# A change to a kernel

A Trainium2 kernel in Tile. Each change is traced through the code before it is run; then its result is given, and at the end why.

## The inputs

From the reference program:

~~~python
D_MODEL = 1024
BATCH = 1
SEQ = 2048
DEPTH = 1
GLA_HEADS = 4
GLA_DK = 64
GLA_DV = 128
GLA_QK_WIDTH = GLA_HEADS * GLA_DK
GLA_WIDTH = GLA_HEADS * GLA_DV
GATE_RANK = 16
GATE_NORMALIZER = 16.0
CHUNK = 64
CONV_WIDTH = D_MODEL // 2
CONV_GROUPS = 8
CONV_K = 3
MIX_WIDTH = GLA_WIDTH + CONV_WIDTH
D_FF = int(math.ceil(8 * D_MODEL / 3 / 256) * 256)
NORM_EPS = 1e-6
COL_Q = GLA_QK_WIDTH
COL_K = GLA_QK_WIDTH
COL_V = GLA_WIDTH
COL_G = GLA_WIDTH
COL_A = GATE_RANK
COL_CB = CONV_WIDTH
COL_CC = CONV_WIDTH
COL_CH = CONV_WIDTH
IN_COLS = COL_Q + COL_K + COL_V + COL_G + COL_A + COL_CB + COL_CC + COL_CH
kernel_name = "hymba_gla_shortconv_block"
_drawn_inputs = setup_inputs
def setup_inputs(seed: int = 0) -> dict:
    key = jax.random.key(seed)
    ks = jax.random.split(key, 16)
    f32 = jnp.float32
    n = lambda k, shape, scale: (jax.random.normal(k, shape, f32) * scale)
    return {
        "x": n(ks[0], (BATCH, SEQ, D_MODEL), 1.0),
        "norm1_g": 1.0 + n(ks[1], (DEPTH, D_MODEL), 0.02),
        "w_in": n(ks[2], (DEPTH, D_MODEL, IN_COLS), D_MODEL ** -0.5),
        "w_gate_up": n(ks[3], (DEPTH, GATE_RANK, GLA_QK_WIDTH), GATE_RANK ** -0.5),
        "b_gate": n(ks[4], (DEPTH, GLA_QK_WIDTH), 0.01),
        "gla_norm_g": 1.0 + n(ks[5], (DEPTH, GLA_DV), 0.02),
        "conv_w": n(ks[6], (DEPTH, CONV_K, CONV_WIDTH), CONV_K ** -0.5),
        "w_out": n(ks[7], (DEPTH, MIX_WIDTH, D_MODEL), MIX_WIDTH ** -0.5),
        "norm2_g": 1.0 + n(ks[8], (DEPTH, D_MODEL), 0.02),
        "w_ffn_gate": n(ks[9], (DEPTH, D_MODEL, D_FF), D_MODEL ** -0.5),
        "w_ffn_up": n(ks[10], (DEPTH, D_MODEL, D_FF), D_MODEL ** -0.5),
        "w_ffn_down": n(ks[11], (DEPTH, D_FF, D_MODEL), D_FF ** -0.5),
        "norm_f_g": 1.0 + n(ks[12], (D_MODEL,), 0.02),
    }
def setup_inputs(seed=0):
    import zlib
    import numpy as np
    out = dict(_drawn_inputs(seed))
    spreads = {}
    factors = {'b_gate': 8.0, 'gla_norm_g': 6.834, 'norm2_g': 4.98, 'norm_f_g': 2.887}
    for name, (base, spread) in spreads.items():
        noise = np.random.default_rng([zlib.crc32(name.encode()), seed]).standard_normal(out[name].shape)
        drawn = base * np.exp(spread * noise) if base else spread * noise
        out[name] = __import__('jax').numpy.asarray(drawn.astype(out[name].dtype))
    for name, factor in factors.items():
        out[name] = (out[name] * factor).astype(out[name].dtype)
    return out
~~~

## The kernel

This version passes the check below.

~~~python
from contextlib import ExitStack
from itertools import chain
import concourse.bass as bass
import concourse.tile as tile
from concourse import mybir
from concourse._compat import with_exitstack
from concourse.masks import make_identity
F32 = mybir.dt.float32
F32R = mybir.dt.float32r
U32 = mybir.dt.uint32
AF = mybir.ActivationFunctionType
ALU = mybir.AluOpType
PSUM = bass.MemoryType.PSUM
DRAM = bass.MemoryType.DRAM
P = 128
D = 1024
SEQ = 2048
PB = 512
NB = SEQ // PB
KD = D // P
PT = PB // P
HEADS = 4
DFF = 2816
NF = DFF // P
GROUPS = (0, 2, 5, 8)
LAST_GROUP = GROUPS[-1]
EPS = 1e-6
PRODUCTS = [
    ("A11", "B11"), ("S2", "T2"), ("S1", "T1"), ("S3", "T3"),
    ("A12", "B21"), ("A22", "T4"), ("S4", "B22"),
]
C_G1, C_G2, C_GF, C_BG, C_GN, C_CW = 0, 8, 16, 24, 26, 27
N_SMALL = 39
@with_exitstack
def tile_hymba_block(ctx, tc, x, xt, win, wa, wgu, wout, wffn, wdown, wdown_first, small, out):
    nc = tc.nc
    act, dve, pool, pe = nc.scalar, nc.vector, nc.gpsimd, nc.tensor
    def pool_of(name, bufs, **kw):
        return ctx.enter_context(tc.tile_pool(name=name, bufs=bufs, **kw))
    const = pool_of("const", 1)
    opp = pool_of("opp", 28)
    rawp = pool_of("rawp", 2)
    wqp = pool_of("wqp", 4)
    tp = pool_of("tp", 9)
    bx = pool_of("bx", 11)
    tiny = pool_of("tiny", 2)
    ps = pool_of("ps", 8, space=PSUM)
    dram = pool_of("dram", 1, space=DRAM)
    ident = const.tile([P, P], F32, name="ident")
    make_identity(nc, ident)
    ones = const.tile([P, P], F32, name="ones")
    dve.memset(ones[:], 1.0)
    mask = const.tile([P, 2, P], F32, name="mask")
    dve.memset(mask[:], 1.0)
    pool.affine_select(
        out=mask[:], in_=mask[:], compare_op=ALU.is_ge, fill=0.0, base=0,
        pattern=[[0, 2], [1, P]], channel_multiplier=-1,
    )
    one_t = ones[:, 0:1]
    sml = const.tile([P, N_SMALL], F32, name="sml")
    nc.sync.dma_start(sml[:], small)
    wgu_sb = const.tile([P, 256], F32, name="wgu_sb")
    wa_sb = const.tile([P, KD, 32], F32, name="wa_sb")
    scores = const.tile([P, HEADS, P], F32, name="scores")
    dve.memset(scores[:], 0.0)
    carry = const.tile([P, HEADS, P], F32, name="carry")
    dve.memset(carry[:], 0.0)
    state = [const.tile([P, P], F32, name=f"state{i}") for i in range(2)]
    halo = const.tile([P, 4, 2], F32, name="halo")
    dve.memset(halo[:], 0.0)
    def scratch(name, n):
        return [
            [dram.tile([P, PB], F32, name=f"{name}{b}_{i}") for i in range(n)] for b in range(NB)
        ]
    s_kq, s_d, s_v, s_g = scratch("sk", 4), scratch("sd", 2), scratch("sv", 4), scratch("sg", 4)
    s_mix, s_x1 = scratch("sm", 4), scratch("sx", KD)
    s_act = [
        [
            {
                n: dram.tile([P, PB], F32, name=f"sa{half}_{m}_{n}")
                for n in ("B11", "B12", "B21", "B22", "T1", "T2", "T3", "T4")
            }
            for m in range(NF // 2)
        ]
        for half in range(2)
    ]
    s_gla = [dram.tile([P, HEADS, PB], F32, name=f"sgla{b}") for b in range(NB)]
    s_rb = [dram.tile([P, PB], F32, name=f"srb{b}") for b in range(NB)]
    def col(c):
        return sml[:, c : c + 1]
    def bank(name="mm"):
        return ps.tile([P, PB], F32, name=name, tag="mm")
    def tt(name):
        return tp.tile([P, PB], F32, name=name, tag="t")
    def bt(name, shape=(P, PB)):
        return bx.tile(list(shape), F32, name=name, tag="b")
    def load(dst, src):
        return nc.sync.dma_start(dst, src)
    def store(dst, src):
        nc.scalar.dma_start(dst, src)
    last_hi, marks = [], [None]
    def split(src, hi, lo):
        last_hi[:] = [act.activation(hi, src, AF.Copy)]
        return dve.tensor_tensor(lo, src, hi.bitcast(F32), ALU.subtract)
    def rsqrt(y, v, l, y0):
        act.activation(l, v, AF.Ln)
        act.activation(y0, l, AF.Exp, scale=-0.5)
        dve.tensor_tensor(l, y0, y0, ALU.mult)
        dve.scalar_tensor_tensor(l, l, -0.5, v, ALU.mult, ALU.mult)
        dve.scalar_tensor_tensor(y, l, 1.5, y0, ALU.add, ALU.mult)
    def column_rstd(ssq, n):
        tot = bank("tot")
        pe.matmul(tot[:], ones[:], ssq[:], start=True, stop=True)
        finish_rstd(ssq, tot, n)
        return ssq
    def finish_rstd(v, tot, n):
        l, y0 = bt("l"), bt("y0")
        dve.tensor_scalar(v[:], tot[:], 1.0 / n, EPS, ALU.mult, ALU.add)
        rsqrt(v[:], v[:], l[:], y0[:])
    background = []
    pace = [0]
    def step():
        while background:
            try:
                next(background[0])
                return
            except StopIteration:
                background.pop(0)
    def tick():
        pace[0] += 1
        if pace[0] % 2 == 0:
            step()
    def drain_background(until=lambda: False):
        while background and not until():
            step()
    def split_op(src):
        o = opp.tile([P, 2, PB], F32R, name="op", tag="op")
        split(src, o[:, 0, :], o[:, 1, :])
        return o
    def no_operands():
        return {b: [] for _, b in PRODUCTS}
    def build(quad, ops, split_first=False):
        def put(n, src):
            ops[n].append(split_op(src[:]))
        def finish(k, t1, b12):
            b22 = quad(k + 4, 1)
            pool.tensor_tensor(t1[:], b22[:], t1[:], ALU.subtract)
            put("T2", t1)
            pool.tensor_tensor(b12[:], b22[:], b12[:], ALU.subtract)
            put("T3", b12)
            b21 = quad(k + 4, 0)
            put("B21", b21)
            pool.tensor_tensor(t1[:], t1[:], b21[:], ALU.subtract)
            put("T4", t1)
            put("B22", b22)
        if split_first:
            t1, b12 = [], []
            for k in range(4):
                t1.append(quad(k, 0))
                put("B11", t1[k])
            for k in range(4):
                b12.append(quad(k, 1))
                pool.tensor_tensor(t1[k][:], b12[k][:], t1[k][:], ALU.subtract)
                put("T1", t1[k])
            for k in range(4):
                finish(k, t1[k], b12[k])
            return
        for k in range(4):
            b11, b12 = quad(k, 0), quad(k, 1)
            t1 = bt("t1")
            put("B11", b11)
            pool.tensor_tensor(t1[:], b12[:], b11[:], ALU.subtract)
            put("T1", t1)
            finish(k, t1, b12)
    def build_first(quad, w, later):
        ops = {b: [] for _, b in PRODUCTS}
        h, o = {}, {}
        quarters = ("A11", "A12"), ("A21", "A22")
        los = []
        for j in range(2):
            for r in range(2):
                o[r, j] = bank()
            for k in range(KD):
                with ExitStack() as stack:
                    if len(los) > 1:
                        stack.enter_context(tc.issue_after(los[-2].ins))
                    h[k, j] = quad(k, j)
                x = opp.tile([P, 2, PB], F32R, name="op", tag="op")
                los.append(split(h[k, j][:], x[:, 0, :], x[:, 1, :]))
                if (j, k) == (0, 3):
                    rbs[1] = column_rstd(later, D)
                name = ("B11", "B12")[j] if k < 4 else ("B21", "B22")[j]
                ops.setdefault(name, []).append(x)
                c = slice(k % 4 * P, (k % 4 + 1) * P)
                for r in range(2):
                    q = w[quarters[r][k // 4]]
                    pe.matmul(o[r, j][:], q[:, 0, c], x[:, 0, :], start=k == 0, stop=False)
                    pe.matmul(o[r, j][:], q[:, 0, c], x[:, 1, :], start=False, stop=False)
                    pe.matmul(o[r, j][:], q[:, 1, c], x[:, 0, :], start=False, stop=k == KD - 1)
        for k in range(4):
            t1 = bt("t1")
            b11, b12, b21, b22 = h[k, 0], h[k, 1], h[k + 4, 0], h[k + 4, 1]
            for n, y, a, b in (
                ("T1", t1, b12, b11), ("T2", t1, b22, t1), ("T3", b12, b22, b12), ("T4", t1, t1, b21)
            ):
                pool.tensor_tensor(y[:], a[:], b[:], ALU.subtract)
                ops[n].append(split_op(y[:]))
        return ops, [(r, j, o[r, j], True) for j in range(2) for r in range(2)]
    def weight_quarter(src):
        n = src.shape[-1]
        h = wqp.tile([P, 2, PB], F32R, name="wq", tag="wq")[:, :, 0:n]
        split(src, h[:, 0, :], h[:, 1, :])
        return h
    def raw_weights(src):
        n = src.shape[-1]
        raw = rawp.tile([P, 4 * PB], F32, name="raw", tag="raw")[:, 0 : 4 * n]
        raw = raw.rearrange("p (a n) -> p a n", a=4)
        load(raw, src)
        return raw
    def unit_weights(src):
        raw = raw_weights(src)
        n = src.shape[-1]
        a11, a12, a22, a21 = [raw[:, i, :] for i in range(4)]
        s1 = rawp.tile([P, PB], F32, name="s1", tag="s1", bufs=1)[:, 0:n]
        w = {"A11": weight_quarter(a11)}
        pool.tensor_tensor(s1, a21, a22, ALU.add)
        pool.tensor_tensor(a21, a11, a21, ALU.subtract)
        pool.tensor_tensor(a11, s1, a11, ALU.subtract)
        w["S2"] = weight_quarter(a11)
        w["S1"] = weight_quarter(s1)
        w["S3"] = weight_quarter(a21)
        w["A12"] = weight_quarter(a12)
        w["A22"] = weight_quarter(a22)
        pool.tensor_tensor(a12, a12, a11, ALU.subtract)
        w["S4"] = weight_quarter(a12)
        return w
    def product_step(o, w, op, k, first):
        n = len(op)
        c = slice(k * P, (k + 1) * P)
        wh, wl = w[:, 0, c], w[:, 1, c]
        xh, xl = op[k][:, 0, :], op[k][:, 1, :]
        pe.matmul(o[:], wh, xh, start=first and k == 0, stop=False, skip_group_check=True)
        pe.matmul(o[:], wh, xl, start=False, stop=False, skip_group_check=True)
        return pe.matmul(o[:], wl, xh, start=False, stop=k == n - 1, skip_group_check=True)
    def unit(src, ops, wide=()):
        w = unit_weights(src)
        o = [None] * 7
        def mul(i, bank_of=None):
            if i in wide:
                return
            o[i] = bank() if bank_of is None else o[bank_of]
            n, m = PRODUCTS[i]
            for k in range(len(ops[m])):
                product_step(o[i], w[n], ops[m], k, bank_of is None)
            tick()
        for i in wide:
            o[i] = bank()
        for k in range(4 if wide else 0):
            for i in wide:
                n, m = PRODUCTS[i]
                product_step(o[i], w[n], ops[m], k, True)
            step()
        mul(0)
        p1 = tt("p1")
        act.activation(p1[:], o[0][:], AF.Copy)
        mul(1)
        u2 = tt("u2")
        marks.append(dve.tensor_tensor(u2[:], o[1][:], p1[:], ALU.add))
        mul(2)
        if wide:
            mul(3)
            dve.tensor_tensor(p1[:], u2[:], o[3][:], ALU.add)
        else:
            mul(3, 1)
            dve.tensor_tensor(p1[:], o[1][:], p1[:], ALU.add)
        c22 = tt("c22")
        dve.tensor_tensor(c22[:], o[2][:], p1[:], ALU.add)
        if wide:
            dve.tensor_tensor(u2[:], u2[:], o[2][:], ALU.add)
            mul(4)
            c11 = tt("c11")
            act.activation(c11[:], o[0][:], AF.Copy)
            dve.tensor_tensor(c11[:], o[4][:], c11[:], ALU.add)
        else:
            mul(4, 0)
            c11 = o[0]
        mul(5)
        dve.tensor_tensor(p1[:], p1[:], o[5][:], ALU.subtract)
        mul(6, None if wide else 2)
        dve.tensor_tensor(u2[:], u2[:], o[6 if wide else 2][:], ALU.add)
        return [(0, 0, c11, not wide), (1, 1, c22, False), (1, 0, p1, False), (0, 1, u2, False)]
    def settled(c, in_psum):
        if not in_psum:
            return c
        s = tt("c11")
        act.activation(s[:], c[:], AF.Copy)
        return s
    last_silu = []
    def silu(c, in_psum):
        s = tt("sg") if in_psum else c
        last_silu[:] = [act.activation(s[:], c[:], AF.Silu)]
        return s
    rbs = {}
    def row_stats(b):
        ssq = tiny.tile([P, PT, 2], F32, name="ssq", tag="ssq")
        for t in range(PT):
            for e in range(2):
                xn = bt("xn")
                r0 = b * PB + t * P
                load(xn[:], x[r0 : r0 + P, e * PB : (e + 1) * PB])
                act.activation(xn[:], xn[:], AF.Square, accum_out=ssq[:, t, e : e + 1])
            yield
        v, l, y0 = [tiny.tile([P, PT], F32, name=n, tag=n) for n in ("msq", "rl", "ry")]
        dve.tensor_tensor(v[:], ssq[:, :, 0], ssq[:, :, 1], ALU.add)
        dve.tensor_scalar(v[:], v[:], 1.0 / D, EPS, ALU.mult, ALU.add)
        rsqrt(v[:], v[:], l[:], y0[:])
        rb_ps = bank("rb_ps")
        for t in range(PT):
            rep = tiny.tile([P, P], F32, name="rep", tag="rep")
            dve.tensor_copy(rep[:], v[:, t : t + 1].to_broadcast([P, P]))
            pe.transpose(rb_ps[:, t * P : (t + 1) * P], rep[:], ident[:])
        rb = bt("rb2")
        act.activation(rb[:], rb_ps[:], AF.Copy)
        store(s_rb[b][:], rb[:])
    raws, first_weights, last_load = {}, {}, []
    def first_stats():
        for j in range(2):
            for k in range(KD):
                h = bt("h") if j else tt("h")
                raws[j, k] = h
                last_load[:] = [load(h[:], xt[j, :, k, :])]
            if j == 0:
                raw = raw_weights(win[0])
        ssq = [tiny.tile([P, PB], F32, name="rb2", tag="rb") for _ in range(2)]
        for j in range(2):
            for k in range(KD):
                if k == 0:
                    act.activation(ssq[j][:], raws[j, k][:], AF.Square)
                else:
                    q = opp.tile([P, 2, PB], F32, name="q", tag="op")
                    act.activation(q[:, 0, :], raws[j, k][:], AF.Square)
                    add = pool if j else dve
                    add.tensor_tensor(ssq[j][:], ssq[j][:], q[:, 0, :], ALU.add)
            if j == 0:
                rbs[0] = column_rstd(ssq[0], D)
                for n, i in (("A11", 0), ("A21", 3), ("A12", 1), ("A22", 2)):
                    first_weights[n] = weight_quarter(raw[:, i, :])
        return ssq[1]
    def scaled(src, g, rb, h=None):
        if h is None:
            h = bt("h")
            load(h[:], src)
        dve.scalar_tensor_tensor(h[:], h[:], g, rb[:], ALU.mult, ALU.mult)
        return h
    def build_h(half, later):
        a = [bank("a_ps") for _ in range(2)]
        for j in range(2):
            b = 2 * half + j
            if half:
                rbs[b] = tiny.tile([P, PB], F32, name="rb2", tag="rb")
                load(rbs[b][:], s_rb[b][:])
        def quad(k, j):
            h = scaled(
                xt[2 * half + j, :, k, :], col(C_G1 + k), rbs[2 * half + j],
                raws.get((2 * half + j, k)),
            )
            p0 = 32 * (k % 4)
            pe.matmul(
                a[j][p0 : p0 + 32, :], wa_sb[:, k, :], h[:], start=k < 4, stop=k >= 4,
                tile_position=(0, p0), skip_group_check=True,
            )
            return h
        first = None
        if half == 0:
            ops, first = build_first(quad, first_weights, later)
        else:
            ops = no_operands()
            build(quad, ops)
        a_sb = [bt("a_sb") for _ in range(2)]
        for j in range(2):
            act.activation(a_sb[j][:], a[j][:], AF.Copy)
            background.append(forget_gate(2 * half + j, a_sb[j]))
        return ops, first
    def forget_gate(b, a_sb):
        em, dn, el = [
            tiny.tile([P, 2, PT], F32, name=n, tag=n, bufs=4) for n in ("em", "dn", "el")
        ]
        for i in range(2):
            z = bank("z")
            pe.matmul(z[:], wgu_sb[:, i * P : (i + 1) * P], a_sb[:], start=True, stop=True)
            bg = col(C_BG + i)
            t1, t2 = bt("g1"), bt("g2")
            act.activation(t1[:], z[:], AF.Abs, bias=bg)
            dve.tensor_scalar(t2[:], z[:], bg, 0.0, ALU.add, ALU.min)
            act.activation(t1[:], t1[:], AF.Exp, scale=-1.0)
            act.activation(t1[:], t1[:], AF.Ln, bias=one_t)
            dve.tensor_tensor(t2[:], t2[:], t1[:], ALU.subtract)
            for t in range(PT):
                s = slice(t * P, (t + 1) * P)
                dve.tensor_tensor_scan(t1[:, s], ones[:], t2[:, s], 0.0, ALU.mult, ALU.add)
            bs = t1.rearrange("p (a b) -> p a b", b=P)
            dd = t2.rearrange("p (a b) -> p a b", b=P)
            act.activation(em[:, i, :], bs[:, :, 63], AF.Exp, scale=1.0 / 16.0)
            dve.tensor_tensor(dd, bs, bs[:, :, 63:64].to_broadcast([P, PT, P]), ALU.subtract)
            act.activation(el[:, i, :], dd[:, :, P - 1], AF.Exp, scale=1.0 / 16.0)
            dve.tensor_tensor(dn[:, i, :], em[:, i, :], el[:, i, :], ALU.mult)
            store(s_d[b][i][:], t2[:])
            yield
        decays[b] = em, dn, el
    def in_proj(half, ops, first):
        def units():
            for u in range(12):
                with ExitStack() as stack:
                    if half == 0 and u == 1:
                        stack.enter_context(tc.issue_after(last_load[0].ins))
                    yield first if u == 0 and first else unit(win[u], ops)
        units = units()
        for dst, i0 in ((s_kq, 0), (s_kq, 2), (s_v, 0), (s_v, 2)):
            for r, j, c, p in next(units):
                store(dst[2 * half + j][i0 + r][:], settled(c, p)[:])
        for i0 in (0, 2):
            for r, j, c, p in next(units):
                store(s_g[2 * half + j][i0 + r][:], silu(c, p)[:])
        background.append(gla_half(half))
        for i0 in (0, 2):
            cc = {(r, j): settled(c, p) for r, j, c, p in next(units)}
            ch = {(r, j): c for r, j, c, _ in next(units)}
            for r in range(2):
                i = i0 + r
                for j in range(2):
                    s = tp.tile([P, PB + 2], F32, name="u", tag="t")
                    dve.tensor_tensor(s[:, 2:], ch[r, j][:], cc[r, j][:], ALU.mult)
                    dve.tensor_copy(s[:, 0:2], halo[:, i, :])
                    dve.tensor_copy(halo[:, i, :], s[:, PB : PB + 2])
                    y = cc[r, j]
                    dve.tensor_scalar(y[:], s[:, 0:PB], col(C_CW + i), None, ALU.mult)
                    for n in (1, 2):
                        dve.scalar_tensor_tensor(
                            y[:], s[:, n : n + PB], col(C_CW + 4 * n + i), y[:], ALU.mult, ALU.add
                        )
            for r, j, c, _ in next(units):
                y = cc[r, j]
                dve.tensor_tensor(y[:], c[:], y[:], ALU.mult)
                store(s_mix[2 * half + j][i0 + r][:], y[:])
    def gla_half(half):
        chunks = [(b, t) for b in (2 * half, 2 * half + 1) for t in range(PT)]
        with tc.issue_after(last_silu[0].ins):
            tables = act.preload_act_table_set("natural_log_exp_and_others")
        with tc.issue_after(tables.ins):
            nxt = gla_load(*chunks[0])
        for n, (b, t) in enumerate(chunks):
            cur = nxt
            s = gla_scores(b, t, *cur)
            yield
            if n + 1 < len(chunks):
                nxt = gla_load(*chunks[n + 1])
            o = gla_outputs(b, t, *s)
            yield
            gla_finish(b, t, *o)
            done.add((b, t))
            yield
    decays = {}
    done = set()
    def gla_load(b, t):
        s = slice(t * P, (t + 1) * P)
        kq, e, vt, g = [bt(n, (P, 4, P)) for n in ("kq", "ee", "vt", "gt")]
        for dst, src in ((kq, s_kq[b]), (e[:, 2:4, :], s_d[b]), (vt, s_v[b]), (g, s_g[b])):
            for i, r in enumerate(src):
                load(dst[:, i, :], r[:, s])
        act.activation(e[:, 0:2, :], e[:, 2:4, :], AF.Exp, scale=-1.0 / 16.0)
        act.activation(e[:, 2:4, :], e[:, 2:4, :], AF.Exp, scale=1.0 / 16.0)
        dve.tensor_tensor(kq[:, 0:2, :], kq[:, 0:2, :], e[:, 0:2, :], ALU.mult)
        dve.scalar_tensor_tensor(
            kq[:, 2:4, :], kq[:, 2:4, :], 0.125, e[:, 2:4, :], ALU.mult, ALU.mult
        )
        return kq, e, vt, g
    def gla_scores(b, t, kq, kt, v, g):
        sc = [ps.tile([P, 2, P], F32, name="sc", tag="mm") for _ in range(2)]
        for i in range(2):
            for e in range(2):
                r = slice(64 * e, 64 * e + 64)
                pe.matmul(sc[e][:, i, :], kq[r, i, :], kq[r, 2 + i, :], start=True, stop=True)
        smv = scores.rearrange("p (i e) c -> p e i c", e=2)
        for e in range(2):
            dve.copy_predicated(smv[:, e], mask[:].bitcast(U32), sc[e][:])
        kt_ps = ps.tile([P, 2, P], F32, name="kt_ps", tag="mm")
        for i in range(2):
            pe.transpose(kt_ps[:, i, :], kq[:, i, :], ident[:])
        v_ps = ps.tile([P, HEADS, P], F32, name="v_ps", tag="mm")
        for h in range(HEADS):
            pe.transpose(v_ps[:, h, :], v[:, h, :], ident[:])
        act.activation(kt[:, 0:2, :], kt_ps[:], AF.Copy)
        act.activation(v[:], v_ps[:], AF.Copy)
        if b or t:
            em = decays[b][0]
            for h in range(HEADS):
                i, r = h // 2, slice(64 * (h % 2), 64 * (h % 2) + 64)
                act.activation(carry[r, h, :], state[i][r, :], AF.Copy, scale=em[r, i, t : t + 1])
        return kq, kt, v, g
    def gla_outputs(b, t, kq, kt, v, g):
        first = b == 0 and t == 0
        _, dn, el = decays[b]
        o = ps.tile([P, HEADS, P], F32, name="o_ps", tag="mm")
        for h in range(HEADS):
            pe.matmul(o[:, h, :], scores[:, h, :], v[:, h, :], start=True, stop=first)
            if not first:
                pe.matmul(o[:, h, :], kq[:, 2 + h // 2, :], carry[:, h, :], start=False, stop=True)
        if b < NB - 1 or t < PT - 1:
            kv = ps.tile([P, 2, P], F32, name="kv", tag="mm")
            for i in range(2):
                for e in range(2):
                    pe.matmul(
                        kv[64 * e : 64 * e + 64, i, :], kt[:, i, 64 * e : 64 * e + 64],
                        v[:, 2 * i + e, :], start=True, stop=True,
                    )
            for i in range(2):
                last = el[:, i, t : t + 1]
                if first:
                    dve.tensor_scalar(state[i][:], kv[:, i, :], last, None, ALU.mult)
                else:
                    kvs = tiny.tile([P, P], F32, name="kvs", tag="kvs")
                    dve.tensor_scalar(kvs[:], kv[:, i, :], last, None, ALU.mult)
                    dve.scalar_tensor_tensor(
                        state[i][:], state[i][:], dn[:, i, t : t + 1], kvs[:], ALU.mult, ALU.add
                    )
        ssq, l, y0 = [tiny.tile([P, HEADS], F32, name=n, tag=n) for n in ("hsq", "hl", "hy")]
        sq = tiny.tile([P, P], F32, name="sq", tag="rep")
        for h in range(HEADS):
            act.activation(sq[:], o[:, h, :], AF.Square, accum_out=ssq[:, h : h + 1])
        dve.tensor_scalar(ssq[:], ssq[:], 1.0 / P, EPS, ALU.mult, ALU.add)
        rsqrt(ssq[:], ssq[:], l[:], y0[:])
        osb = bt("osb", (P, HEADS, P))
        rs = ssq[:].rearrange("p (h c) -> p h c", c=1).to_broadcast([P, HEADS, P])
        dve.tensor_tensor(osb[:], o[:], rs, ALU.mult)
        return osb, g
    def gla_finish(b, t, osb, g):
        ot = ps.tile([P, HEADS, P], F32, name="ot", tag="mm")
        for h in range(HEADS):
            pe.transpose(ot[:, h, :], osb[:, h, :], ident[:])
        dve.scalar_tensor_tensor(osb[:], ot[:], col(C_GN), g[:], ALU.mult, ALU.mult)
        store(s_gla[b][:, :, t * P : (t + 1) * P], osb[:])
    def plain_weights(src, n):
        raw = rawp.tile([P, 4, PB], F32, name="raw", tag="raw")
        load(raw[:, 0:n, :], src)
        for i in range(n):
            h = weight_quarter(raw[:, i, :])
            for k in range(4):
                yield h[:, 0, k * P : (k + 1) * P], h[:, 1, k * P : (k + 1) * P]
    def sum_squares(ssq, y, first):
        if first:
            act.activation(ssq[:], y, AF.Square)
        else:
            q = tt("q")
            act.activation(q[:], y, AF.Square)
            pool.tensor_tensor(ssq[:], ssq[:], q[:], ALU.add)
    def build_mix(half):
        ops = []
        for k in range(KD):
            pair = []
            for j in range(2):
                b = 2 * half + j
                m = bt("m")
                load(m[:], s_gla[b][:, k, :] if k < HEADS else s_mix[b][k - HEADS][:])
                pair.append(split_op(m[:]))
            ops.append(pair)
        return ops
    def rb_later(ssq, b):
        for _ in range(4):
            yield
        rb = column_rstd(ssq, D)
        store(s_rb[b][:], rb[:])
        yield
    def out_proj(half, ops):
        ssq = [tiny.tile([P, PB], F32, name=f"ssx{j}", tag=f"ssx{j}", bufs=1) for j in range(2)]
        ws = chain.from_iterable(plain_weights(wout[u], 4) for u in range(4))
        for d0 in range(0, KD, 2):
            o = {(e, j): bank() for e in range(2) for j in range(2)}
            for k in range(KD):
                for e in range(2):
                    wh, wl = next(ws)
                    for j in range(2):
                        m = ops[k][j]
                        pe.matmul(o[e, j][:], wh, m[:, 0, :], start=k == 0, stop=False)
                        pe.matmul(o[e, j][:], wh, m[:, 1, :], start=False, stop=False)
                    for j in range(2):
                        pe.matmul(
                            o[e, j][:], wl, ops[k][j][:, 0, :], start=False, stop=k == KD - 1
                        )
                tick()
            for e in range(2):
                for j in range(2):
                    b, dt = 2 * half + j, d0 + e
                    y = tt("y")
                    load(y[:], xt[b, :, dt, :])
                    dve.tensor_tensor(y[:], y[:], o[e, j][:], ALU.add)
                    store(s_x1[b][dt][:], y[:])
                    sum_squares(ssq[j], y[:], dt == 0)
        for j in range(2):
            background.append(rb_later(ssq[j], 2 * half + j))
    def build_h2(half):
        rb = []
        for j in range(2):
            r = tiny.tile([P, PB], F32, name="rb2", tag="rb")
            load(r[:], s_rb[2 * half + j][:])
            rb.append(r)
        ops, before = no_operands(), marks[-3]
        def quad(k, j):
            with ExitStack() as stack:
                if before is not None:
                    stack.enter_context(tc.issue_after(before.ins))
                return scaled(s_x1[2 * half + j][k][:], col(C_G2 + k), rb[j])
        build(quad, ops, True)
        return ops
    def ffn_up(half, ops):
        for m in range(NF // 2):
            us = unit(wffn[2 * m], ops, range(7) if m == 0 else ())
            sg = {(r, j): silu(c, p) for r, j, c, p in us}
            for r, j, c, _ in unit(wffn[2 * m + 1], ops):
                s = sg[r, j]
                dve.tensor_tensor(s[:], c[:], s[:], ALU.mult)
            b11, b12, b21, b22 = [sg[r, j] for r in range(2) for j in range(2)]
            t1, t2, t3, t4 = [bt(n) for n in ("t1", "t2", "t3", "t4")]
            dst = s_act[half][m]
            for n, y in (("B11", b11), ("B21", b21), ("B22", b22), ("B12", b12)):
                if n != "B12" or half == 1 and m >= LAST_GROUP:
                    store(dst[n][:], y[:])
            for y, p, q in ((t1, b12, b11), (t2, b22, t1), (t3, b22, b12), (t4, t2, b21)):
                pool.tensor_tensor(y[:], p[:], q[:], ALU.subtract)
            background.insert(0, store_later(dst, zip(("T1", "T2", "T3", "T4"), (t1, t2, t3, t4))))
    def store_later(dst, values):
        for n, y in values:
            yield
            with tc.issue_after(last_hi[0].ins):
                store(dst[n][:], y[:])
    def act_op(half, m, n):
        a = bt("av")
        load(a[:], s_act[half][m][n][:])
        return split_op(a[:])
    def ffn_down(half):
        y = {}
        for u, m0 in enumerate(GROUPS):
            ms = range(m0, m0 + (3 if u else 2))
            last = m0 == LAST_GROUP
            if last:
                drain_background()
            ops = {n: [act_op(half, m, n) for m in ms] for _, n in PRODUCTS}
            if u == 0:
                for d in range(KD):
                    pair = opp.tile([P, 2, PB], F32, name="y", tag="op") if d < KD - 1 else None
                    for j in range(2):
                        y[d, j] = bt("y")[:] if pair is None else pair[:, j, :]
                        load(y[d, j], s_x1[2 * half + j][d][:])
            if last and half:
                ssq = [
                    tiny.tile([P, PB], F32, name=f"ssx{j}", tag=f"ssx{j}", bufs=1) for j in range(2)
                ]
            for d0 in range(0, KD, 2):
                src = wdown[4 * u - 4 + d0 // 2] if u else wdown_first[d0 // 2]
                if last and half and d0 == KD - 2:
                    last_unit(src, ops, [act_op(half, m, "B12") for m in ms], y, ssq)
                    break
                for r, j, c, p in unit(src, ops):
                    yy = y[d0 + r, j]
                    eng = dve if p or last and half and r != j else pool
                    eng.tensor_tensor(yy, c[:], yy, ALU.add)
                    if last and half:
                        sum_squares(ssq[j], yy, d0 == 0 and r == j)
                    elif last:
                        store(s_x1[2 * half + j][d0 + r][:], yy)
        if half == 0:
            background.append(finish_later(half))
    def finish_later(half):
        for j in range(2):
            ssq = tiny.tile([P, PB], F32, name="ssx0", tag="ssx0", bufs=1)
            for d in range(KD):
                y = bt("y")
                load(y[:], s_x1[2 * half + j][d][:])
                yield
                sum_squares(ssq, y[:], d == 0)
            yield
            rb = column_rstd(ssq, D)
            for d in range(KD):
                y = bt("y")
                load(y[:], s_x1[2 * half + j][d][:])
                yield
                dve.scalar_tensor_tensor(y[:], y[:], col(C_GF + d), rb[:], ALU.mult, ALU.mult)
                store(out[2 * half + j, :, d, :], y[:])
    def last_unit(src, ops, b12, y, ssq):
        raw = raw_weights(src)
        w = [weight_quarter(raw[:, i, :]) for i in (0, 1, 3, 2)]
        columns = (ops["B11"], ops["B21"]), (b12, ops["B22"])
        with tc.issue_after(last_hi[0].ins):
            act.preload_act_table_set("natural_log_exp_and_others")
        def norm(j, qs):
            tot = bank("tot")
            for i, q in enumerate(qs):
                pe.matmul(tot[:], ones[:], q[:], start=i == 0, stop=i == len(qs) - 1)
            finish_rstd(qs[0], tot, D)
        def scale(j, rb):
            for d in range(KD):
                yy = y[d, j]
                if d % 3 == 1:
                    act.activation(yy, yy, AF.Copy, scale=col(C_GF + d))
                    pool.tensor_tensor(yy, yy, rb[:], ALU.mult)
                else:
                    dve.scalar_tensor_tensor(
                        yy, yy, col(C_GF + d), rb[:], ALU.mult, ALU.mult
                    )
                load(out[2 + j, :, d, :], yy)
        qs = [ssq[:1], ssq[1:]]
        for j in range(2):
            for r in range(2):
                o = bank()
                with ExitStack() as stack:
                    if j or r:
                        stack.enter_context(tc.issue_after(done.ins))
                    for i in range(2):
                        for k in range(len(b12)):
                            done = product_step(o, w[2 * r + i], columns[j][i], k, i == 0)
                yy = y[KD - 2 + r, j]
                dve.tensor_tensor(yy, o[:], yy, ALU.add)
                q = tt("q")
                act.activation(q[:], yy, AF.Square)
                qs[j].append(q)
                if j and not r:
                    norm(0, qs[0])
        norm(1, qs[1])
        for j in range(2):
            scale(j, qs[j][0])
    act.preload_act_table_set("natural_log_exp_and_others")
    later = first_stats()
    load(wa_sb[:], wa)
    load(wgu_sb[:], wgu)
    for half in range(2):
        ops, first = build_h(half, later)
        if half == 0:
            background.extend([row_stats(2), row_stats(3)])
        in_proj(half, ops, first)
    for half in range(2):
        drain_background(lambda: (2 * half + 1, PT - 1) in done)
        out_proj(half, build_mix(half))
    for half in range(2):
        ffn_up(half, build_h2(half))
        ffn_down(half)
    drain_background()
_INS = ["x", "xt", "win", "wa", "wgu", "wout", "wffn", "wdown", "wdown_first", "small"]
_OUTS = [((NB, P, KD, PB), "float32")]
def _layout(i):
    import numpy as np
    c = np.ascontiguousarray
    x = np.asarray(i["x"])[0]
    w = np.asarray(i["w_in"])[0]
    q, k, v, g, a = 0, 256, 512, 1024, 1536
    cb, cc, ch = 1552, 2064, 2576
    def tiles(m, c0):
        return m[:, c0 : c0 + P].reshape(-1, P, P)
    def unit(m, c0, c1):
        t0, t1 = tiles(m, c0), tiles(m, c1)
        quads = [t0[:4], t0[4:], t1[4:], t1[:4]]
        return np.stack(quads).transpose(2, 0, 1, 3).reshape(P, 4, PB)
    win = [unit(w, s, s + P) for s in (k, q, v, v + 256, g, g + 256)]
    for i0 in (0, 256):
        win += [unit(w, s + i0, s + i0 + P) for s in (cc, ch, cb)]
    wa = np.zeros((P, KD, 32), w.dtype)
    wa[:, :, :16] = w[:, a : a + 16].reshape(KD, P, 16).transpose(1, 0, 2)
    wgu = np.zeros((4, 32, 256), w.dtype)
    wgu[:, :16] = np.asarray(i["w_gate_up"])[0]
    wg, wu = np.asarray(i["w_ffn_gate"])[0], np.asarray(i["w_ffn_up"])[0]
    ff = []
    for m in range(NF // 2):
        ff += [unit(s, 2 * m * P, (2 * m + 1) * P) for s in (wg, wu)]
    def stream(m, n, group):
        t = np.stack([tiles(m, d * P) for d in range(KD)])
        t = t.reshape(KD // group, group, -1, P, P).transpose(0, 2, 1, 3, 4).reshape(n, 16, P, P)
        return t.transpose(0, 2, 1, 3).reshape(n, P, 4, PB)
    wd = np.asarray(i["w_ffn_down"])[0]
    def down(m0, n):
        us = []
        for d0 in range(0, KD, 2):
            t0, t1 = [tiles(wd, (d0 + e) * P)[2 * m0 : 2 * (m0 + n)] for e in range(2)]
            us.append(np.stack([t0[0::2], t0[1::2], t1[1::2], t1[0::2]]))
        return np.stack(us).transpose(0, 3, 1, 2, 4).reshape(-1, P, 4, n * P)
    small = np.concatenate(
        [
            np.asarray(i["norm1_g"])[0].reshape(8, P),
            np.asarray(i["norm2_g"])[0].reshape(8, P),
            np.asarray(i["norm_f_g"]).reshape(8, P),
            np.asarray(i["b_gate"])[0].reshape(2, P),
            np.asarray(i["gla_norm_g"])[0].reshape(1, P),
            np.asarray(i["conv_w"])[0].reshape(12, P),
        ]
    ).T
    return {
        "x": c(x),
        "xt": c(x.reshape(NB, PB, KD, P).transpose(0, 3, 2, 1)),
        "win": c(np.stack(win)),
        "wa": wa,
        "wgu": wgu.reshape(P, 256),
        "wout": c(stream(np.asarray(i["w_out"])[0], 4, 2)),
        "wffn": c(np.stack(ff)),
        "wdown": c(np.concatenate([down(m0, 3) for m0 in (2, 5, 8)])),
        "wdown_first": c(down(0, 2)),
        "small": c(small),
    }
def kernel(**inputs):
    import numpy as _np
    import concourse.bacc as _bacc
    import concourse.tile as _tile
    from concourse import mybir as _mybir
    from concourse.bass_utils import run_bass_kernel_spmd as _run
    nc = _bacc.Bacc("TRN2", target_bir_lowering=False, num_devices=1)
    given = _layout(inputs)
    arrays, args = {}, []
    for name in _INS:
        a = given[name]
        arrays[f"in_{name}_dram"] = a
        args.append(
            nc.dram_tensor(
                f"in_{name}_dram", a.shape, _mybir.dt.from_np(a.dtype), kind="ExternalInput"
            ).ap()
        )
    for i, (shape, dtype) in enumerate(_OUTS):
        dt = _mybir.dt.from_np(_np.dtype(dtype))
        args.append(nc.dram_tensor(f"out_{i}_dram", shape, dt, kind="ExternalOutput").ap())
    with _tile.TileContext(nc, schedule_with_timeline_sim=True) as tc:
        tile_hymba_block(tc, *args)
    r = _run(nc, [arrays], core_ids=[0])
    o = r.results[0]["out_0_dram"]
    return o.transpose(0, 3, 2, 1).reshape(1, SEQ, D)
~~~

## The check

Each version is built for the chip and then run in the instruction-level simulator with its race detector on. The run must end, and the outputs must be finite and agree with the reference within bounds. A version can fail by a data race, a semaphore race, a deadlock, NaN or inf, wrong values, a read of memory that it has not written, or a refusal by the build. The simulator fills memory that was never written with NaN and refuses most reads of bytes that still belong to an earlier tile. Tile gives a tile its slot at its first write; tiles of one tag take their slots in the order in which the code first writes them, while other ready work may be reordered; a deadlock over slots is found when the kernel is built.

## Change 1, to the kernel above

~~~diff
--- before.py
+++ after.py
@@ -42,15 +42,18 @@
     rawp = pool_of("rawp", 2)
     wqp = pool_of("wqp", 4)
     tp = pool_of("tp", 9)
-    bx = pool_of("bx", 11)
     tiny = pool_of("tiny", 2)
     ps = pool_of("ps", 8, space=PSUM)
     dram = pool_of("dram", 1, space=DRAM)
-    ident = const.tile([P, P], F32, name="ident")
+    mixing = ExitStack()
+    mixer = mixing.enter_context(tc.tile_pool(name="mixer", bufs=1))
+    mtiny = mixing.enter_context(tc.tile_pool(name="mtiny", bufs=2))
+    bx = [mixing.enter_context(tc.tile_pool(name="bx", bufs=11)), None]
+    ident = mixer.tile([P, P], F32, name="ident")
     make_identity(nc, ident)
     ones = const.tile([P, P], F32, name="ones")
     dve.memset(ones[:], 1.0)
-    mask = const.tile([P, 2, P], F32, name="mask")
+    mask = mixer.tile([P, 2, P], F32, name="mask")
     dve.memset(mask[:], 1.0)
     pool.affine_select(
         out=mask[:], in_=mask[:], compare_op=ALU.is_ge, fill=0.0, base=0,
@@ -59,14 +62,14 @@
     one_t = ones[:, 0:1]
     sml = const.tile([P, N_SMALL], F32, name="sml")
     nc.sync.dma_start(sml[:], small)
-    wgu_sb = const.tile([P, 256], F32, name="wgu_sb")
-    wa_sb = const.tile([P, KD, 32], F32, name="wa_sb")
-    scores = const.tile([P, HEADS, P], F32, name="scores")
+    wgu_sb = mixer.tile([P, 256], F32, name="wgu_sb")
+    wa_sb = mixer.tile([P, KD, 32], F32, name="wa_sb")
+    scores = mixer.tile([P, HEADS, P], F32, name="scores")
     dve.memset(scores[:], 0.0)
-    carry = const.tile([P, HEADS, P], F32, name="carry")
+    carry = mixer.tile([P, HEADS, P], F32, name="carry")
     dve.memset(carry[:], 0.0)
-    state = [const.tile([P, P], F32, name=f"state{i}") for i in range(2)]
-    halo = const.tile([P, 4, 2], F32, name="halo")
+    state = [mixer.tile([P, P], F32, name=f"state{i}") for i in range(2)]
+    halo = mixer.tile([P, 4, 2], F32, name="halo")
     dve.memset(halo[:], 0.0)
     def scratch(name, n):
         return [
@@ -77,7 +80,7 @@
     s_act = [
         [
             {
-                n: dram.tile([P, PB], F32, name=f"sa{half}_{m}_{n}")
+                n: dram.tile([P, 2, PB], F32, name=f"sa{half}_{m}_{n}")
                 for n in ("B11", "B12", "B21", "B22", "T1", "T2", "T3", "T4")
             }
             for m in range(NF // 2)
@@ -93,12 +96,12 @@
     def tt(name):
         return tp.tile([P, PB], F32, name=name, tag="t")
     def bt(name, shape=(P, PB)):
-        return bx.tile(list(shape), F32, name=name, tag="b")
+        return bx[0].tile(list(shape), F32, name=name, tag="b")
     def load(dst, src):
         return nc.sync.dma_start(dst, src)
     def store(dst, src):
         nc.scalar.dma_start(dst, src)
-    last_hi, marks = [], [None]
+    last_hi, marks, raw_loads = [], [None], []
     def split(src, hi, lo):
         last_hi[:] = [act.activation(hi, src, AF.Copy)]
         return dve.tensor_tensor(lo, src, hi.bitcast(F32), ALU.subtract)
@@ -215,7 +218,7 @@
         n = src.shape[-1]
         raw = rawp.tile([P, 4 * PB], F32, name="raw", tag="raw")[:, 0 : 4 * n]
         raw = raw.rearrange("p (a n) -> p a n", a=4)
-        load(raw, src)
+        raw_loads.append(load(raw, src))
         return raw
     def unit_weights(src):
         raw = raw_weights(src)
@@ -302,7 +305,7 @@
         return s
     rbs = {}
     def row_stats(b):
-        ssq = tiny.tile([P, PT, 2], F32, name="ssq", tag="ssq")
+        ssq = mtiny.tile([P, PT, 2], F32, name="ssq", tag="ssq")
         for t in range(PT):
             for e in range(2):
                 xn = bt("xn")
@@ -310,13 +313,13 @@
                 load(xn[:], x[r0 : r0 + P, e * PB : (e + 1) * PB])
                 act.activation(xn[:], xn[:], AF.Square, accum_out=ssq[:, t, e : e + 1])
             yield
-        v, l, y0 = [tiny.tile([P, PT], F32, name=n, tag=n) for n in ("msq", "rl", "ry")]
+        v, l, y0 = [mtiny.tile([P, PT], F32, name=n, tag=n) for n in ("msq", "rl", "ry")]
         dve.tensor_tensor(v[:], ssq[:, :, 0], ssq[:, :, 1], ALU.add)
         dve.tensor_scalar(v[:], v[:], 1.0 / D, EPS, ALU.mult, ALU.add)
         rsqrt(v[:], v[:], l[:], y0[:])
         rb_ps = bank("rb_ps")
         for t in range(PT):
-            rep = tiny.tile([P, P], F32, name="rep", tag="rep")
+            rep = mtiny.tile([P, P], F32, name="rep", tag="rep")
             dve.tensor_copy(rep[:], v[:, t : t + 1].to_broadcast([P, P]))
             pe.transpose(rb_ps[:, t * P : (t + 1) * P], rep[:], ident[:])
         rb = bt("rb2")
@@ -383,7 +386,7 @@
         return ops, first
     def forget_gate(b, a_sb):
         em, dn, el = [
-            tiny.tile([P, 2, PT], F32, name=n, tag=n, bufs=4) for n in ("em", "dn", "el")
+            mtiny.tile([P, 2, PT], F32, name=n, tag=n, bufs=4) for n in ("em", "dn", "el")
         ]
         for i in range(2):
             z = bank("z")
@@ -518,13 +521,13 @@
                 if first:
                     dve.tensor_scalar(state[i][:], kv[:, i, :], last, None, ALU.mult)
                 else:
-                    kvs = tiny.tile([P, P], F32, name="kvs", tag="kvs")
+                    kvs = mtiny.tile([P, P], F32, name="kvs", tag="kvs")
                     dve.tensor_scalar(kvs[:], kv[:, i, :], last, None, ALU.mult)
                     dve.scalar_tensor_tensor(
                         state[i][:], state[i][:], dn[:, i, t : t + 1], kvs[:], ALU.mult, ALU.add
                     )
-        ssq, l, y0 = [tiny.tile([P, HEADS], F32, name=n, tag=n) for n in ("hsq", "hl", "hy")]
-        sq = tiny.tile([P, P], F32, name="sq", tag="rep")
+        ssq, l, y0 = [mtiny.tile([P, HEADS], F32, name=n, tag=n) for n in ("hsq", "hl", "hy")]
+        sq = mtiny.tile([P, P], F32, name="sq", tag="rep")
         for h in range(HEADS):
             act.activation(sq[:], o[:, h, :], AF.Square, accum_out=ssq[:, h : h + 1])
         dve.tensor_scalar(ssq[:], ssq[:], 1.0 / P, EPS, ALU.mult, ALU.add)
@@ -603,9 +606,10 @@
             r = tiny.tile([P, PB], F32, name="rb2", tag="rb")
             load(r[:], s_rb[2 * half + j][:])
             rb.append(r)
-        ops, before = no_operands(), marks[-3]
+        ops, before, loads = no_operands(), marks[-3], raw_loads[-2]
         def quad(k, j):
             with ExitStack() as stack:
+                stack.enter_context(tc.issue_after(loads.ins))
                 if before is not None:
                     stack.enter_context(tc.issue_after(before.ins))
                 return scaled(s_x1[2 * half + j][k][:], col(C_G2 + k), rb[j])
@@ -620,22 +624,23 @@
                 dve.tensor_tensor(s[:], c[:], s[:], ALU.mult)
             b11, b12, b21, b22 = [sg[r, j] for r in range(2) for j in range(2)]
             t1, t2, t3, t4 = [bt(n) for n in ("t1", "t2", "t3", "t4")]
-            dst = s_act[half][m]
-            for n, y in (("B11", b11), ("B21", b21), ("B22", b22), ("B12", b12)):
-                if n != "B12" or half == 1 and m >= LAST_GROUP:
-                    store(dst[n][:], y[:])
             for y, p, q in ((t1, b12, b11), (t2, b22, t1), (t3, b22, b12), (t4, t2, b21)):
                 pool.tensor_tensor(y[:], p[:], q[:], ALU.subtract)
-            background.insert(0, store_later(dst, zip(("T1", "T2", "T3", "T4"), (t1, t2, t3, t4))))
-    def store_later(dst, values):
+            values = [("B11", b11), ("B21", b21), ("B22", b22)]
+            if half == 1 and m >= LAST_GROUP:
+                values.append(("B12", b12))
+            values += [("T1", t1), ("T2", t2), ("T3", t3), ("T4", t4)]
+            background.insert(0, split_later(s_act[half][m], values))
+    def split_later(dst, values):
         for n, y in values:
+            o = bx[1].tile([P, 2, PB], F32R, name="so", tag="so")
+            split(y[:], o[:, 0, :], o[:, 1, :])
+            store(dst[n][:], o[:].bitcast(F32))
             yield
-            with tc.issue_after(last_hi[0].ins):
-                store(dst[n][:], y[:])
     def act_op(half, m, n):
-        a = bt("av")
-        load(a[:], s_act[half][m][n][:])
-        return split_op(a[:])
+        o = opp.tile([P, 2, PB], F32R, name="op", tag="op")
+        load(o[:].bitcast(F32), s_act[half][m][n][:])
+        return o
     def ffn_down(half):
         y = {}
         for u, m0 in enumerate(GROUPS):
@@ -649,7 +654,8 @@
                     pair = opp.tile([P, 2, PB], F32, name="y", tag="op") if d < KD - 1 else None
                     for j in range(2):
                         y[d, j] = bt("y")[:] if pair is None else pair[:, j, :]
-                        load(y[d, j], s_x1[2 * half + j][d][:])
+                        with tc.issue_after(raw_loads[-1].ins):
+                            load(y[d, j], s_x1[2 * half + j][d][:])
             if last and half:
                 ssq = [
                     tiny.tile([P, PB], F32, name=f"ssx{j}", tag=f"ssx{j}", bufs=1) for j in range(2)
@@ -739,6 +745,11 @@
     for half in range(2):
         drain_background(lambda: (2 * half + 1, PT - 1) in done)
         out_proj(half, build_mix(half))
+    mixing.close()
+    bx[:] = [
+        ctx.enter_context(tc.tile_pool(name=n, bufs=bufs, reuse_waits="tile"))
+        for n, bufs in (("fx", 11), ("fo", 3))
+    ]
     for half in range(2):
         ffn_up(half, build_h2(half))
         ffn_down(half)
~~~

### Trace

1. Hunks in order.
- Pools: `bx` leaves `ctx`; `mixer` (1), `mtiny` (2) and `bx` (11) open on a separate `mixing` stack; `ident` and `mask` move to `mixer`.
- `wgu_sb`, `wa_sb`, `scores`, `carry`, `state`, `halo` move to `mixer`.
- `s_act` DRAM tiles grow from `[P, PB]` to `[P, 2, PB]`, F32.
- `bt` draws from `bx[0]`; new list `raw_loads`.
- `raw_weights` records its load.
- `row_stats`, `forget_gate`, `gla_outputs`: small tiles move to `mtiny`.
- `build_h2`: `issue_after(raw_loads[-2])` around `quad`.
- `ffn_up`: stores replaced by `split_later` (tag "so", `bx[1]`, F32R); `act_op` loads a split pair into tag "op".
- `ffn_down`: `y` loads follow `raw_loads[-1]`.
- Main: `mixing.close()`, then `bx` becomes "fx" (11) and "fo" (3).

2. Is a tile of a closed pool touched after `mixing.close()`? The half-1 `drain_background` runs until `(3, 3) in done`. The queue is first in, first out, so every `forget_gate`, `row_stats` and `gla_half` has emitted its work by then. At the close the queue holds at most `rb_later` generators. These use `tiny` tiles `ssx0/ssx1`, `ones` in `const`, and `bt`, which looks up `bx[0]` at call time. `ident` and `mask` have no reader in the FFN. Closed.

3. Are the `rb_later` stores emitted before their loads? Half 0's two generators take about 11 steps; `out_proj(1)` ticks 32 times, 16 steps, so they finish before the close. Half 1's two remain. `ffn_up(0)` at m=0 is wide: 4 steps from the `step()` in the k loop, 3 or 4 from the up unit. Then `split_later` goes in front with 7 values. Each later m gives 14 ticks, 7 steps, and adds 7 values, so `rb_later(2)` mostly stalls. `drain_background()` at `last` in `ffn_down(0)` empties the queue before `build_h2(1)` loads `s_rb[2]`, `s_rb[3]`. Order holds.

4. Are the `s_act` stores emitted before `act_op` reads them? Old `store_later` had 4 values; the new one has 7, or 8 for half 1 with m>=8. A generator with 7 values emits one per step; the step that meets `StopIteration` pops it and serves the next generator in the same call. So m's 7 values are all emitted during m+1. In half 1: m=8 has 8 values, m=9's 7 steps leave T4 of m=8; m=9's generator goes in front, T4 of m=9 is left too; m=10's 8 wait. Group u=0 reads m=0,1, u=1 reads 2–4, u=2 reads 5–7, all emitted. Group 8–10 is read after `drain_background()`. B12 for m 8–10 in half 1 is stored and read by `last_unit`. No unwritten read.

5. Do the longer lives of `sg` tiles (tag "t", 9 slots) deadlock? m's tiles B11 (`sg`), B21 (`p1`), B22 (`c22`) are now read in m+1's steps 1–3, emitted at ticks of the gate unit. Gate unit of m+1 allocates `p1`, `u2`, `c22`, then `sg`: B12 is released by the pool subtractions, so at most 3+3 or 4+3 are live, and the up unit adds 3 after the old ones are split: 4+3. In half 1, m>=8, B12 is the 4th step, still within the gate unit or early in the up unit: at most 4+1+3=8. At m=0 wide: `p1,u2,c22,c11`, 4+3. After m=10, `ffn_down` u=0 units hold 3 beside 4 and tick. Within 9.

6. Tag "b" in "fx" (11): t1–t4 of m are split in steps 4–7 of m+1; m+1's four are allocated at its end. Half 1 leftovers: T4 of m=8, T4 of m=9, four of m=10, two `y` tiles at d=7: 8. `finish_later(0)` is appended behind and holds `y`, `l`, `y0` briefly: at most one `y` across a yield while stalled. Total 9 to 11; `act_op` no longer takes "av" tiles. `build_h2(1)` with `split_first` holds 8 plus `b22`, `b21`: 10, with no ticks inside; `finish_later` has not started, as it is appended after the last unit. `y[7, j]` of half 0 are released after their stores. Fits. Tag "so" (3): split then store at once, released by the store.

7. Tag "op" (28): u=0 holds 14 ops plus 7 `y` pairs; u=1 holds 21+7=28. Loads into "op" are now sync-queue DMAs that wait for slots. u=1's loads need u=0's ops freed, which needs u=0's last unit, whose raw weight load is emitted earlier on the same queue. u=0's loads need `build_h2` ops freed by `ffn_up`'s last unit, also earlier. Last unit: three B12 loads need slots while 28 are live; `last_unit` reads only B11, B21, B22, so the T ops free after the third unit. Its `raw_weights` load comes after but is not needed to free them. No cycle appears.

8. New `issue_after` edges: `raw_loads[-2]` in `build_h2(0)` is `win[10]` of half 1, in `build_h2(1)` a `wdown` load; `raw_loads[-1]` is the last `wffn` load. All are emitted earlier, so the edges point backwards. The list is long enough.

9. Space per partition. "fx" 11×2 KiB = 22 KiB reuses the size of `bx`; "fo" needs 3×4 = 12 KiB. Freed: `mixer` 512+1024+1024+1024+2048+2048+1024+32 = 8736 B; `mtiny` `rep` 1024, `kvs` 1024, small tags about 900 B padded: near 11.6 KiB, about 0.4 KiB short of 12. Whole FFN phase: opp 114688, rawp 16384+2048, wqp 16384, tp 9×2080=18720 (for `PB+2`), tiny 4096+4096, const about 700, fx 22528, fo 12288: about 211,930 B against roughly 212,992 B (208 KiB, the Trainium skill, "SBUF — State Buffer"). About 1 KiB remains; it fits narrowly. The mixing pools were opened last, so the close frees the top of the stack.

10. Operand types. The store reads `o[:].bitcast(F32)` into an F32 DRAM tile, and the load writes `o[:].bitcast(F32)` from it. The Trainium skill, "DMA: Bandwidth & Descriptors", states that a float32r destination always casts and a cast needs the GpSimd queue; the bitcast makes both sides float32, so the sync-queue load is a plain copy. The matmul then reads an F32R tile written by a DMA rather than rounded by an engine; the bytes are those `split` rounded. Whether the build checks the producer of an F32R operand, the Trainium skill does not say.

11. Reuse of freed bytes: "fx"/"fo" sit over `bx` and `mixer` bytes still read by half 1's `build_mix` splits and `gla_finish`. `reuse_waits="tile"` orders those; its meaning is not printed.

12. Weighing: no unwritten read, no slot cycle, space fits by about 1 KiB. The riskiest new access is the F32R operand filled by DMA, closed by `load(o[:].bitcast(F32), ...)`; next the byte reuse after the close and the space margin. The forecast is a pass, with a build refusal the main alternative.

Verdict before the run: it passes the check (chance of passing: 62 in 100).

### Result

The version passed the check. It also gave the right result on a Trainium2 chip.

## Why change 1 passed

A near version deadlocked:

~~~text
DeadlockException: Deadlock detected!
Tile t2_10352 (needed by I-10356, InstTensorTensor from kernel.py::628) is waiting for a slot of tag 'b' of pool 'fx' (bufs=11); all of that tag's slots are held by t1_10351, t4_10063, t4_7444, t4_7735, t4_8026, t4_8317, t4_8608, t4_8899, t4_9190, t4_9481, t4_9772.
Tile raw_11205 (needed by I-11206, InstDMACopy from kernel.py::101) is waiting for a slot of tag 'raw' (without tag= or offset=, a tile's tag is its name) of pool 'rawp' (bufs=2); all of that tag's slots are held by raw_10989, raw_11097.
[cut]
~~~

From that version to this one:

~~~diff
--- before.py
+++ after.py
@@ -634,8 +634,8 @@
     def split_later(dst, values):
         for n, y in values:
-            yield
             o = bx[1].tile([P, 2, PB], F32R, name="so", tag="so")
             split(y[:], o[:, 0, :], o[:, 1, :])
             store(dst[n][:], o[:].bitcast(F32))
+            yield
     def act_op(half, m, n):
         o = opp.tile([P, 2, PB], F32R, name="op", tag="op")
~~~

The tightest place is the step budget in `ffn_up`. A non-wide `unit` ticks 7 times, two units give 14 ticks, and `tick()` steps on every second one: 7 steps per m. `split_later` carries 7 values, and `background.insert(0, ...)` puts each new generator ahead of the last one. A value not emitted within those 7 steps waits until `ffn_down`.

The `yield` after `store(dst[n][:], o[:].bitcast(F32))` makes every step do work, so T4 of m is split in the seventh step of m+1. In half 1 the groups with 8 values leave only T4 of m=8 and m=9, which fits 11 slots.

The near version yields first. Its first step emits nothing, six values follow, and T4 is pushed behind the next generator. Each m leaves one `t4` whose reader is emitted only in `ffn_down`. The message shows this: ten `t4` tiles plus `t1_10351` hold all 11 slots of tag 'b', and `t2_10352` waits. This is m=10, likely of half 0. The wait of `raw_11205` likely follows from it. The build found the cycle, so no program existed.

The old `store_later` also yielded first, but its 4 values needed only 5 of the 7 steps.

The rule comes from the code and the message: a slot returns only after the tile's last reader, so that reader must not be emitted behind work that needs the slot where it depends on that work, as it can through the order in which tiles of one tag take their slots.

The trace in hindsight. Step 4 decided it: "m's 7 values are all emitted during m+1", with the slot count of step 6. Step 12 did not rank this zero margin as the main risk.

Step 3 is false in "`rb_later(2)` mostly stalls": it stores at its fifth step, inside m=0's 7 or 8; `rb_later(3)` stalls until `ffn_down(0)`.

Step 9 is false in "about 0.4 KiB short": 8736+2048+832 = 11616 B, 672 B short, assuming 32-byte padding. Its total near 211,930 B stands.

Step 11 rested on the unprinted meaning of `reuse_waits`; step 9 guessed the allocator's reuse. The build accepted the space and the DMA-filled F32R operand, and the chip run gave the right result.

To carry over. When a change adds items to a deferred generator that is stepped at a fixed pace and inserted at the front of the queue, count the steps available before the next insertion against the steps needed, including the place of the `yield`. Any item left over holds its pool slot, so multiply it by the loop trips and compare with `bufs`.
